# Hybrid layer: RMSNorm, gated convolution, memory cross-attention, windowed attention, output projection

A Trainium2 kernel in Tile, and a series of changes to it. Each change is traced through the code, then its result is given.

The layer runs over eleven token chunks twice, convolution and memory cross-attention first and windowed attention second, and then over 33 token blocks for the output projection with its norm. Weights and activations are split into high and low float32r parts, and `project` sums 24 matmuls into one PSUM tile of tag "z". Attention units are generators that `Pipe` steps in stages during and between projections, so that ScalarE, VectorE and GpSimd work on softmax while TensorE runs the next projection. `Prep` loads, normalises and splits the next chunk during the current one, with the row scales kept in the DRAM tiles `rowd`. The framework derives all semaphores from tile accesses, and each tag's `bufs` decides how many of its tiles can live at once.

## The inputs

The reference program's inputs, by name, type and shape:

~~~text
x_prompt: float32 [1, 4096, 1024]
x_sample: float32 [8, 8, 1024]
mem_prompt: float32 [1, 256, 1024]
cache_win_k: float32 [1, 8, 128, 2, 64]
cache_win_v: float32 [1, 8, 128, 2, 64]
state_conv: float32 [1, 8, 2, 256]
cache_mem_k: float32 [1, 8, 256, 4, 64]
cache_mem_v: float32 [1, 8, 256, 4, 64]
norm_pre: float32 [1, 1024]
norm_post: float32 [1, 1024]
norm_mem: float32 [1, 1024]
w_in: float32 [1, 1024, 2816]
conv_w: float32 [1, 3, 256]
attn_sinks: float32 [1, 8]
w_mem_kv: float32 [1, 1024, 512]
w_out: float32 [1, 1024, 1024]
~~~

## The kernel

This version passes the check below. Parts that the changes do not touch are left out, as marked.

~~~python
from contextlib import ExitStack
import concourse.bass as bass
import concourse.tile as tile
from concourse import mybir
from concourse.masks import make_identity
from concourse._compat import with_exitstack
F32 = mybir.dt.float32
F32R = mybir.dt.float32r
U8 = mybir.dt.uint8
AF = mybir.ActivationFunctionType
ALU = mybir.AluOpType
AX = mybir.AxisListType
P = 128
D = 1024
KT = D // P
HD = 64
NS = 64
NB = 8
N0 = 256
NC = 384
NCH = 11
EPS = 1e-6
SCALE = 0.125
NEG = -3.0e38
def chunk_tokens(c):
    return N0 if c == 0 else NC
def chunk_start(c):
    return 0 if c == 0 else N0 + (c - 1) * NC
def f(ap):
    return ap.bitcast(F32)
@with_exitstack
def hybrid_layer(ctx: ExitStack, tc: tile.TileContext, a: dict):
    nc = tc.nc
    TE, V, S, G, DMA = nc.tensor, nc.vector, nc.scalar, nc.gpsimd, nc.sync
    const = ctx.enter_context(tc.tile_pool(name="const", bufs=1))
    wpool = ctx.enter_context(tc.tile_pool(name="wpool", bufs=12))
    rawpool = ctx.enter_context(tc.tile_pool(name="rawpool", bufs=2))
    tiny = ctx.enter_context(tc.tile_pool(name="tiny", bufs=4))
    ps = ctx.enter_context(tc.tile_pool(name="ps", bufs=1, space=bass.MemoryType.PSUM))
    proj = ctx.enter_context(ExitStack())
    xpool = proj.enter_context(tc.tile_pool(name="xpool", bufs=2, side="right"))
    hpool = proj.enter_context(tc.tile_pool(name="hpool", bufs=20, side="right"))
    def psum(tag, name):
        return ps.tile([P, 512], F32, tag=tag, name=name, bufs={"z": 3, "s": 2, "t": 2}.get(tag, 1))
    ident = const.tile([P, P], F32, name="ident")
    make_identity(nc, ident)
    ones = const.tile([P, 1], F32, name="ones")
    V.memset(ones, 1.0)
    mhalf = const.tile([P, 4], F32, name="mhalf")
    G.memset(mhalf, -0.5)
    gpre = const.tile([P, KT], F32, name="gpre")
    gmem = const.tile([P, KT], F32, name="gmem")
    convw = const.tile([P, 2, 3], F32, name="convw")
    sink = const.tile([P, 8], F32, name="sink")
    nsink = const.tile([P, 8], F32, name="nsink")
    wmask = const.tile([P, 2, P], U8, name="wmask")
    zs = const.tile([P, 14, NS], F32, name="zs")
    mix_s = const.tile([P, 8, NS], F32, name="mix_s")
    rowd = [tc.dram_tile([chunk_tokens(c) + (NS if c == 0 else 0)], F32, name=f"rowd{c}") for c in range(NCH)]
    mixd = [tc.dram_tile([P, 8, chunk_tokens(c)], F32, name=f"mixd{c}") for c in range(NCH)]
    def split(hi, lo, src, hi_engine=S):
        if hi_engine is S:
            S.copy(hi, src)
        else:
            hi_engine.tensor_copy(hi, src)
        V.tensor_tensor(lo, src, f(hi), op=ALU.subtract)
    def load_weight(src, name, rawpool=rawpool):
        w = wpool.tile([P, 2, 1024], F32R, tag="w", name=name)
        for i in range(2):
            cs = slice(512 * i, 512 * i + 512)
            raw = rawpool.tile([P, 512], F32, tag="raw", name=f"{name}r{i}")
            DMA.dma_start(raw, src[:, cs])
            split(w[:, 0, cs], w[:, 1, cs], raw)
        return w
    def prep_load(c, ph):
        ns = NS if c == 0 else 0
        n = ns + chunk_tokens(c)
        xh = []
        for half in range(2):
            t = xpool.tile([P, 4, NC], F32, tag="x", name=f"x{ph}_{c}_{half}")
            src = a["xt0"] if c == 0 else a["xt"][c - 1]
            DMA.dma_start(t[:, :, :n], src[:, 4 * half : 4 * half + 4, :])
            xh.append(t)
        return [xh[k // 4][:, k % 4, :n] for k in range(KT)]
    def col_blocks(c):
        if c == 0:
            return [(32, 0, NS), (0, NS, P), (1, NS + P, P)]
        return [(2 + 3 * (c - 1) + i, i * P, P) for i in range(3)]
    class Prep:
        def __init__(self, c, ph, sqpool=None):
            self.c, self.ph, self.sqpool = c, ph, sqpool
            self.n = (NS if c == 0 else 0) + chunk_tokens(c)
            self.h = []
        def load(self):
            self.x = prep_load(self.c, self.ph)
        def squares(self, ks):
            c, n, x, sqpool = self.c, self.n, self.x, self.sqpool
            for k in ks:
                if k == 0:
                    self.acc = sqpool.tile([P, NC], F32, tag="acc", name=f"acc{c}", bufs=1)
                    S.activation(self.acc[:, :n], x[k], AF.Square)
                else:
                    sq = sqpool.tile([P, NC], F32, tag="sq", name=f"sq{c}_{k}")
                    S.activation(sq[:, :n], x[k], AF.Square)
                    add = V if c == 0 else G
                    add.tensor_tensor(self.acc[:, :n], self.acc[:, :n], sq[:, :n], op=ALU.add)
        def stats(self):
            c = self.c
            ss = psum("z", f"ss{c}")
            blocks = [(off, P) for off in range(0, self.n, P)]
            for i, (off, w) in enumerate(blocks):
                TE.matmul(ss[:w, i : i + 1], self.acc[:, off : off + w], ones, start=True, stop=True)
            self.rms(None, blocks, ss)
        def rms(self, ss, blocks, whole=None):
            c = self.c
            ms = tiny.tile([P, 4], F32, tag="ms", name=f"ms{c}")
            r = tiny.tile([P, 4], F32, tag="r", name=f"r{c}", bufs=2)
            nb = self.n // P
            if whole is not None:
                V.tensor_scalar(ms[:, :nb], whole[:, :nb], 1.0 / D, EPS, op0=ALU.mult, op1=ALU.add)
            else:
                for i, (off, w) in enumerate(blocks):
                    V.tensor_scalar(ms[:w, i : i + 1], ss[i][:w, 0:1], 1.0 / D, EPS, op0=ALU.mult, op1=ALU.add)
            G.tensor_tensor(r[:, :nb], ms[:, :nb], mhalf[:, :nb], op=ALU.pow)
            if len(blocks) > nb:
                G.tensor_tensor(r[:NS, nb : nb + 1], ms[:NS, nb : nb + 1], mhalf[:NS, 0:1], op=ALU.pow)
            DMA.dma_start(rowd[c][self.n % P : self.n].rearrange("(b p) -> p b", p=P), r[:, : self.n // P],
                          allow_slow_non_contiguous=True)
            if c == 0:
                DMA.dma_start(rowd[c][0:NS].rearrange("(p b) -> p b", b=1), r[:NS, self.n // P : self.n // P + 1],
                              allow_slow_non_contiguous=True)
            self.r, self.blocks = r, blocks
        def spread(self):
            if self.c == 0 and self.sqpool is not None:
                self.rb = psum("s", f"rb{self.ph}_{self.c}")
                for i, (off, w) in enumerate(self.blocks):
                    TE.matmul(self.rb[:, off : off + w], self.r[:w, i : i + 1].to_broadcast([w, P]), ident[:w, :w], start=True, stop=True)
            else:
                self.rb = xpool.tile([P, NC], F32, tag="rb", name=f"rb{self.ph}_{self.c}", bufs=1)
                DMA.dma_start(self.rb[:, : self.n], rowd[self.c].partition_broadcast(P))
        def scale(self, ks):
            for k in ks:
                V.scalar_tensor_tensor(self.x[k], self.x[k], gpre[:, k : k + 1], self.rb[:, : self.n], op0=ALU.mult, op1=ALU.mult)
        def split(self, ks):
            n = self.n
            for k in ks:
                hi = hpool.tile([P, NC], F32R, tag="h", name=f"hi{self.ph}_{self.c}_{k}")
                lo = hpool.tile([P, NC], F32R, tag="h", name=f"lo{self.ph}_{self.c}_{k}")
                split(hi[:, :n], lo[:, :n], self.x[k])
                self.h.append((hi[:, :n], lo[:, :n]))
        def rest(self):
            blocks = [(off, P) for off in range(NS, self.n, P)] + [(0, NS)]
            ss = tiny.tile([P, 4], F32, tag="ss0", name="ss0", bufs=1)
            for i, (off, w) in enumerate(blocks):
                S.activation(self.nat[i][:w], self.nat[i][:w], AF.Square, accum_out=ss[:w, i : i + 1])
            self.rms([ss[:, i : i + 1] for i in range(len(blocks))], blocks)
            self.spread()
            for k in range(KT):
                self.scale([k])
                self.split([k])
        def load_rows(self, pool):
            self.nat = []
            for i, src in enumerate((a["x_p"][0:P, :], a["x_p"][P : 2 * P, :], a["x_s"])):
                t = pool.tile([P, D], F32, tag="nat", name=f"nat{i}", bufs=3)
                DMA.dma_start(t[: src.shape[0]], src)
                self.nat.append(t)
    class Pipe:
        def __init__(self):
            self.waiting, self.new, self.first, self.second, self.third = [], [], [], [], []
        def add(self, unit):
            self.waiting.append(unit)
        def start(self):
            self.third, self.second = self.second, self.first
            for u in self.second:
                next(u)
            self.first, self.new = self.new, []
            if self.waiting:
                self.new = [self.waiting.pop(0)]
                next(self.new[0])
        def advance(self):
            for u in self.third:
                next(u, None)
            self.third = []
        def drain(self):
            while self.waiting or self.new or self.first or self.second or self.third:
                self.start()
                self.advance()
    def project(h, w, n, name, mid=None):
        z = psum("z", name)
        i = 0
        for k in range(KT):
            if k == KT // 2 and mid is not None:
                mid()
            whi = w[:, 0, k * P : (k + 1) * P]
            wlo = w[:, 1, k * P : (k + 1) * P]
            for l, r in ((whi, h[k][0]), (whi, h[k][1]), (wlo, h[k][0])):
                TE.matmul(z[:, :n], l, r, start=i == 0, stop=i == 3 * KT - 1)
                i += 1
        return z
    def silu_gate(dst, z, n):
        S.activation(dst, z[:, :n], AF.Tanh, scale=0.5)
        V.scalar_tensor_tensor(dst, dst, 1.0, z[:, :n], op0=ALU.add, op1=ALU.mult)
    def stack_q(q0, q1, z, n):
        S.copy(q0[0:64, :n], z[0:64, :n])
        S.copy(q1[64:128, :n], z[64:128, :n])
        V.tensor_tensor(q0[64:128, :n], z[0:64, :n], f(q0[0:64, :n]), op=ALU.subtract)
        V.tensor_tensor(q1[0:64, :n], z[64:128, :n], f(q1[64:128, :n]), op=ALU.subtract)
    with ExitStack() as px:
        cp = px.enter_context(tc.tile_pool(name="conv", bufs=2))
        sqp = px.enter_context(tc.tile_pool(name="sq", bufs=2))
        prep = Prep(0, "x", sqp)
        with tc.tile_pool(name="first", bufs=12) as first:
            prep.load_rows(first)
            prep.load()
            DMA.dma_start(gpre, a["gpre"])
            wx = [load_weight(a["w_in"][0], "wx0", first)]
            with tc.high_priority():
                prep.rest()
            wx += [load_weight(a["w_in"][i], f"wx{i}", first) for i in range(1, 12)]
            DMA.dma_start(convw, a["convw"])
            DMA.dma_start(gmem, a["gmem"])
            DMA.dma_start(sink, a["sinks"].partition_broadcast(P))
            V.tensor_scalar(nsink, sink, -1.0, None, op0=ALU.mult)
            wmf = first.tile([P, 2, P], F32, tag="raw", name="wmf")
            DMA.dma_start(wmf, a["wmask"])
            G.tensor_copy(wmask, wmf)
        kv = px.enter_context(tc.tile_pool(name="memkv", bufs=1))
        qp = px.enter_context(tc.tile_pool(name="xq", bufs=4))
        gp = px.enter_context(tc.tile_pool(name="xg", bufs=2))
        pp = px.enter_context(tc.tile_pool(name="xp", bufs=2))
        mk = kv.tile([P, 2, 4, 256], F32R, name="mk")
        mv = kv.tile([P, 2, 2, 4, HD], F32R, name="mv")
        def mem_kv():
            acc = [psum("s", f"mem_acc{m}") for m in range(2)]
            sacc = cp.tile([P, NC], F32, tag="tmp", name="msacc", bufs=1)
            for k in range(KT):
                xm = pp.tile([P, 256], F32, tag="p", name=f"xm{k}")
                DMA.dma_start(xm, a["memt"][:, k, :])
                wm = pp.tile([P, 512], F32, tag="pt", name=f"wm{k}", bufs=3)
                DMA.dma_start(wm, a["wmem"][:, k, :])
                if k == 0:
                    S.activation(sacc[:, :256], xm, AF.Square)
                else:
                    sq = sqp.tile([P, NC], F32, tag="sq", name=f"msq{k}")
                    S.activation(sq[:, :256], xm, AF.Square)
                    G.tensor_tensor(sacc[:, :256], sacc[:, :256], sq[:, :256], op=ALU.add)
                V.tensor_scalar(xm, xm, gmem[:, k : k + 1], None, op0=ALU.mult)
                for m in range(2):
                    TE.matmul(acc[m], xm[:, m * P : (m + 1) * P], wm, start=k == 0, stop=k == KT - 1)
            ss = psum("pv", "mem_ss")
            for m in range(2):
                TE.matmul(ss[:, m : m + 1], sacc[:, m * P : (m + 1) * P], ones, start=True, stop=True)
            for m in range(2):
                ms = tiny.tile([P, 4], F32, tag="ms", name=f"mms{m}")
                V.tensor_scalar(ms[:, 0:1], ss[:, m : m + 1], 1.0 / D, EPS, op0=ALU.mult, op1=ALU.add)
                rm = tiny.tile([P, 4], F32, tag="ms", name=f"mrm{m}")
                G.tensor_tensor(rm[:, 0:1], ms[:, 0:1], mhalf[:, 0:1], op=ALU.pow)
                o = pp.tile([P, 512], F32, tag="p", name=f"mkv{m}")
                V.tensor_scalar(o, acc[m], rm[:, 0:1], None, op0=ALU.mult)
                DMA.dma_start(a["o_memk"][m * P : (m + 1) * P, :], o[:, 0:256])
                DMA.dma_start(a["o_memv"][m * P : (m + 1) * P, :], o[:, 256:512])
                for j in range(2):
                    src = o[:, 256 + 128 * j : 384 + 128 * j].rearrange("p (h d) -> p h d", h=2)
                    split(mv[:, m, j, 0:4:3, :], mv[:, m, j, 1:3, :], src)
                t = psum("t", f"mkt{m}")
                for j in range(2):
                    TE.transpose(t[:, j * P : (j + 1) * P], o[:, j * P : (j + 1) * P], ident)
                for h in range(4):
                    j, r = h // 2, (h % 2) * 64
                    src = t[r : r + 64, j * P : (j + 1) * P]
                    for half in range(2):
                        S.copy(mk[half * 64 : half * 64 + 64, 0, h, m * P : (m + 1) * P], src)
                    for half in range(2):
                        V.tensor_tensor(mk[half * 64 : half * 64 + 64, 1, h, m * P : (m + 1) * P], src,
                                        f(mk[r : r + 64, 0, h, m * P : (m + 1) * P]), op=ALU.subtract)
        def xattn_unit(c, h, q, g, off0, nb):
            w = nb * P
            j, hh = h // 2, h % 2
            p = pp.tile([P, 3, 256], F32, tag="p", name=f"xp{c}_{h}")
            mx = tiny.tile([P, 4], F32, tag="mx", name=f"xmx{c}_{h}")
            nm = tiny.tile([P, 4], F32, tag="nm", name=f"xnm{c}_{h}")
            den = tiny.tile([P, 4], F32, tag="den", name=f"xden{c}_{h}")
            rd = tiny.tile([P, 4], F32, tag="rd", name=f"xrd{c}_{h}")
# ... lines 284 to 301 left out
            for kt in range(2):
# ... lines 303 to 305 left out
                pt = pp.tile([P, 2, NC], F32R, tag="pt", name=f"xpt{c}_{h}_{kt}", bufs=3)
# ... lines 307 to 314 left out
        def join(g, o, half, name):
            r, other = slice(half * 64, half * 64 + 64), slice(64 - half * 64, 128 - half * 64)
            tmp = cp.tile([P, NC], F32, tag="tmp", name=f"xtmp{name}", bufs=1)
            t = tmp[r, : o.shape[-1]]
            S.copy(t, o[other])
            V.tensor_tensor(t, o[r], t, op=ALU.add)
            G.tensor_tensor(g, g, t, op=ALU.mult)
        ub_prev = [None, None]
        def conv_stage(c, ct, h, n, ns):
            np_ = n - ns
            z_c = project(h, wx[4 * ct], n, f"zcc{c}_{ct}", pipe.start)
            ub = cp.tile([P, 2 + NC], F32, tag="ub", name=f"ub{c}_{ct}")
            S.copy(ub[:, 2 : 2 + np_], z_c[:, ns:n])
            if ns:
                us = cp.tile([P, NB, 10], F32, tag="us", name=f"us{ct}")
# ... lines 330 to 337 left out
            acc = cp.tile([P, NC], F32, tag="cacc", name=f"cacc{c}_{ct}")
# ... lines 339 to 343 left out
            ub_prev[ct] = tiny.tile([P, 2], F32, tag=f"tail{ct}", name=f"tail{c}_{ct}", bufs=2)
# ... lines 345 to 355 left out
            th = cp.tile([P, NC], F32, tag="th", name=f"cth{c}_{ct}")
# ... lines 357 to 367 left out
        def gates(c, h, n, ns):
            g = gp.tile([P, 2, NC], F32, tag="g", name=f"xg{c}")
            for j in range(2):
                silu_gate(g[:, j, :n], project(h, wx[8 + j], n, f"zmg{c}_{j}", pipe.start), n)
                if j == 1 and ns:
                    V.tensor_copy(zs[:, 12:14, :], g[:, :, :ns])
                yield g
        def queries(c, h, n, ns, g):
            for j in range(2):
                z = project(h, wx[10 + j], n, f"zmq{c}_{j}", pipe.start)
                qs = []
                for i in range(2):
                    qs.append(qp.tile([P, NC], F32R, tag="q", name=f"xq{c}_{j}{i}"))
                stack_q(qs[0], qs[1], z, n)
                if ns:
                    S.copy(zs[:, 10 + j, :], z[:, :ns])
                for i in range(2):
                    pipe.add(xattn_unit(c, 2 * j + i, qs[i], g, ns, (n - ns) // P))
                yield
        def xc_slots(c, h, n, ns):
            def attn():
                for g in gates(c, h, n, ns):
                    yield
                for _ in queries(c, h, n, ns, g):
                    yield
                outs.append((c, g, ns, n))
            conv = [conv_stage(c, ct, h, n, ns) for ct in range(2)]
            order = {0: [conv[0], conv[1], attn()], 1: [conv[0], attn(), conv[1]]}.get(c, [attn(), conv[0], conv[1]])
            for stage in order:
                yield from stage
        outs = []
        for c in range(NCH):
            ns = NS if c == 0 else 0
            n = ns + chunk_tokens(c)
            nxt = Prep(c + 1, "x", sqp) if c + 1 < NCH else Prep(0, "w")
            for slot, _ in enumerate(xc_slots(c, prep.h, n, ns)):
                pipe.advance()
                if slot == 1:
                    nxt.load()
                if slot == 4 and c == 0:
                    mem_kv()
                if nxt.sqpool is not None:
                    if 2 <= slot <= 5:
                        nxt.squares([2 * (slot - 2), 2 * (slot - 2) + 1])
                    if slot == 6:
                        nxt.stats()
                if slot == 7:
                    nxt.spread()
                if slot in (8, 9):
                    nxt.scale(range(4 * (slot - 8), 4 * (slot - 8) + 4))
                if slot == 10:
                    nxt.split(range(KT))
            prep = nxt
            if c > 0:
                pipe.drain()
                for c_, g_, ns_, n_ in outs:
                    DMA.dma_start(mixd[c_][:, 2:4, :], g_[:, :, ns_:n_])
                outs.clear()
    ww = [load_weight(a["w_in"][12 + i], f"ww{i}") for i in range(10)]
    pw = ctx.enter_context(ExitStack())
    if True:
        kp = pw.enter_context(tc.tile_pool(name="wk", bufs=1))
        qp = pw.enter_context(tc.tile_pool(name="wq", bufs=8))
        gp = pw.enter_context(tc.tile_pool(name="wg", bufs=2))
        vp_ = pw.enter_context(tc.tile_pool(name="wv", bufs=7))
        pp = pw.enter_context(tc.tile_pool(name="wp", bufs=2))
        negs = kp.tile([P, 2, P], F32, name="negs")
# ... lines 435 to 437 left out
        def window_unit(b, off, boff, kvh, qs, kst, g, vt, vt_prev):
            first = b == 0
            sm = pp.tile([P, 4, P], F32, tag="sm", name=f"sm{b}_{kvh}")
            for half in range(2):
                s = psum("s", f"ws{b}_{kvh}_{half}")
                s3 = s.rearrange("p (h k) -> p h k", h=2)
                for hh in range(2):
                    for part in range(2):
                        TE.matmul(s3[:, hh, :], qs[2 * (2 * half + hh) + kvh][:, off : off + P],
                                  kst[:, 2 * kvh + part, boff : boff + 2 * P], start=part == 0, stop=part == 1)
                S.copy(sm[:, 2 * half : 2 * half + 2, :], s3[:, :, P : 2 * P])
                V.copy_predicated(sm[:, 2 * half : 2 * half + 2, :], wmask, negs if first else s3[:, :, 0:P])
            mx = tiny.tile([P, 4], F32, tag="mx", name=f"wmx{b}_{kvh}")
            V.tensor_reduce(mx, sm, axis=AX.X, op=ALU.max)
            nm = tiny.tile([P, 4], F32, tag="nm", name=f"wnm{b}_{kvh}")
            V.scalar_tensor_tensor(nm, mx, -SCALE, nsink[:, 4 * kvh : 4 * kvh + 4], op0=ALU.mult, op1=ALU.min)
            es = tiny.tile([P, 4], F32, tag="es", name=f"wes{b}_{kvh}")
            V.tensor_tensor(es, nm, sink[:, 4 * kvh : 4 * kvh + 4], op=ALU.add)
            S.activation(es, es, AF.Exp)
            den = tiny.tile([P, 4], F32, tag="den", name=f"wden{b}_{kvh}")
            for hh in range(4):
                S.activation(sm[:, hh, :], sm[:, hh, :], AF.Exp, bias=nm[:, hh : hh + 1], scale=SCALE,
                             accum_out=den[:, hh : hh + 1])
            V.tensor_tensor(den, den, es, op=ALU.add)
            rd = tiny.tile([P, 4], F32, tag="rd", name=f"wrd{b}_{kvh}")
            V.reciprocal(rd, den)
            V.tensor_scalar(rd, rd, 0.5, None, op0=ALU.mult)
            V.tensor_tensor(sm, sm, rd.unsqueeze(2).to_broadcast([P, 4, P]), op=ALU.mult)
            yield 1
            t = psum("t", f"wt{b}_{kvh}")
            for hh in range(4):
                TE.transpose(t[:, hh * P : (hh + 1) * P], sm[:, hh, :], ident)
            pt = pp.tile([P, 2, 4, P], F32R, tag="pt", name=f"wpt{b}_{kvh}")
            t3 = t.rearrange("p (h q) -> p h q", h=4)
            split(pt[:, 0], pt[:, 1], t3)
            steps = []
            if not first:
                pv = pp.tile([P, 2, 4, P], F32R, tag="pv", name=f"wpv{b}_{kvh}")
                for part in range(2):
                    G.affine_select(pv[:, part], f(pt[:, part]), pattern=[[0, 4], [-1, P]], compare_op=ALU.is_gt, fill=0.0,
                                    base=0, channel_multiplier=1)
                steps += [(vt_prev, pv[:, 0]), (vt_prev, pv[:, 1])]
            for part in range(2):
                G.affine_select(pt[:, part], f(pt[:, part]), pattern=[[0, 4], [1, P]], compare_op=ALU.is_ge, fill=0.0,
                                base=0, channel_multiplier=-1)
            steps += [(vt, pt[:, 0]), (vt, pt[:, 1])]
            yield 1
            o = psum("pv", f"wo{b}_{kvh}")
# ... lines 486 to 489 left out
            tmp = pp.tile([P, 512], F32, tag="tmp", name=f"wtmp{b}_{kvh}")
# ... lines 491 to 495 left out
        for c in range(NCH):
# ... lines 497 to 501 left out
            kst = wpool.tile([P, 2, 1024], F32R, tag="w", name=f"kst{c}").rearrange("p a (b k) -> p (a b) k", b=2)
# ... lines 503 to 509 left out
            for kvh in range(2):
# ... lines 511 to 514 left out
                for half in range(2):
                    V.tensor_tensor(kst[half * 64 : half * 64 + 64, 2 * kvh + 1, P : P + m], src,
                                    f(kst[kvh * 64 : kvh * 64 + 64, 2 * kvh, P : P + m]), op=ALU.subtract)
            if ns:
                S.copy(zs[:, 4, :], z[:, :ns])
            if last:
                kl = pp.tile([P, P], F32, tag="tmp", name="kl")
# ... lines 522 to 525 left out
            vT = pp.tile([P, NC], F32, tag="tmp", name=f"vT{c}")
            S.copy(vT[:, :n], z[:, :n])
            if ns:
                V.tensor_copy(zs[:, 5, :], vT[:, :ns])
            if last:
                DMA.dma_start(a["o_vp"], vT[:, n - P : n])
            pipe.advance()
            vts = []
            g = gp.tile([P, 4, NC], F32, tag="g", name=f"wg{c}")
            for j in range(4):
                z = project(h, ww[2 + j], n, f"zag{c}_{j}", pipe.start)
                silu_gate(g[:, j, :n], z, n)
                pipe.advance()
                if j == 0:
                    for b, off, w in col_blocks(c):
                        if w == P:
                            t = psum("t", f"vtp{b}")
                            TE.transpose(t[:, 0:P], vT[:, off : off + P], ident)
                            vt = vp_.tile([P, 4, HD], F32R, tag="v", name=f"vt{b}")
                            split(vt[:, 0:4:3, :], vt[:, 1:3, :], t[:, 0:P].rearrange("p (h d) -> p h d", h=2))
                            vts.append(vt)
                if j == 1 and nxt is not None:
                    nxt.load()
                    nxt.spread()
            if ns:
                V.tensor_copy(zs[:, 6:10, :], g[:, :, :ns])
            qs = []
            for j in range(4):
                if j == 3 and nxt is not None:
                    nxt.split(range(KT))
                z = project(h, ww[6 + j], n, f"zq{c}_{j}", pipe.start if j < 3 else None)
                q0 = qp.tile([P, NC], F32R, tag="q", name=f"wq{c}_{j}0")
                q1 = qp.tile([P, NC], F32R, tag="q", name=f"wq{c}_{j}1")
                stack_q(q0, q1, z, n)
                qs += [q0, q1]
                if ns:
                    S.copy(zs[:, j, :], z[:, :ns])
                if nxt is not None and j < 3:
                    nxt.scale([(0, 1, 2), (3, 4, 5), (6, 7)][j])
                if j < 3:
                    pipe.advance()
                if j == 2:
                    pipe.drain()
                    if done is not None:
                        done()
            i = 0
            for b, off, w in col_blocks(c):
                if w == P:
                    for kvh in range(2):
                        pipe.add(window_unit(b, off, off - ns, kvh, qs, kst, g, vts[i], v_prev[0]))
                    v_prev[0] = vts[i]
                    i += 1
            def done(c=c, g=g, ns=ns, n=n):
                DMA.dma_start(mixd[c][:, 4:8, :], g[:, :, ns:n])
            prep = nxt
    proj.close()
    wo = [load_weight(a["w_out"][k], f"wo{k}") for k in range(KT)]
    if True:
        yps = [ctx.enter_context(tc.tile_pool(name=f"yp{i}", bufs=1, side="right")) for i in range(2)]
        yc = ctx.enter_context(tc.tile_pool(name="yc", bufs=1, side="right"))
        gpost = yc.tile([P, D], F32, name="gpost")
        DMA.dma_start(gpost, a["gpost"].partition_broadcast(P))
        def y_block(b, i, pipe=None):
            yp = yps[i % 2]
            if b == 32:
                m, raw = NS, mix_s
                xsrc, dst = a["x_s"], a["o_ys"]
            else:
                m = P
                c = 0 if b < 2 else 1 + (b - 2) // 3
                off = b * P - chunk_start(c)
                raw = yp.tile([P, 8, P], F32, tag="mix", name=f"mix{b}")
                DMA.dma_start(raw, mixd[c][:, :, off : off + P])
                xsrc, dst = a["x_p"][b * P : (b + 1) * P, :], a["o_yp"][b * P : (b + 1) * P, :]
            hi = yp.tile([P, 8, P], F32R, tag="mhi", name=f"mhi{b}")
            lo = yp.tile([P, 8, P], F32R, tag="mlo", name=f"mlo{b}")
            split(hi[:, :, :m], lo[:, :, :m], raw)
            xr = yp.tile([P, D], F32, tag="xr", name=f"xr{b}")
            DMA.dma_start(xr[:m], xsrc)
            st = tiny.tile([P, 4], F32, tag="ms", name=f"yst{b}")
            y = []
            yn = yp.tile([P, D], F32, tag="yn", name=f"yn{b}")
            for half in range(2):
                acc = psum("z" if i < 6 or i % 2 == 0 else "s", f"y{b}_{half}")
                cs = slice(half * 512, half * 512 + 512)
                j = 0
                for k in range(KT):
                    if k == KT // 2 and pipe is not None:
                        pipe.start()
                    for l, r in ((hi, 0), (lo, 0), (hi, 1)):
                        TE.matmul(acc[:m], l[:, k, :m], wo[k][:, r, cs], start=j == 0, stop=j == 3 * KT - 1)
                        j += 1
                S.activation(yn[:m, cs], acc[:m], AF.Square, accum_out=st[:m, half : half + 1])
                y.append(acc)
                if pipe is not None:
                    pipe.advance()
            V.tensor_tensor(st[:m, 2:3], st[:m, 0:1], st[:m, 1:2], op=ALU.add)
            V.tensor_scalar(st[:m, 2:3], st[:m, 2:3], 1.0 / D, EPS, op0=ALU.mult, op1=ALU.add)
            G.tensor_tensor(st[:m, 3:4], st[:m, 2:3], mhalf[:m, 0:1], op=ALU.pow)
            for half in range(2):
                cs = slice(half * 512, half * 512 + 512)
                V.scalar_tensor_tensor(yn[:m, cs], y[half][:m], st[:m, 3:4], gpost[:m, cs], op0=ALU.mult, op1=ALU.mult)
                add = V if i == 32 else G
                add.tensor_tensor(yn[:m, cs], yn[:m, cs], xr[:m, cs], op=ALU.add)
                if i == 32:
                    DMA.dma_start(dst[:, cs], yn[:m, cs])
            if i < 32:
                DMA.dma_start(dst, yn[:m])
        def transpose_to(dst, srcs, name):
            t = psum("t", name)
            off = 0
            for s_, r in srcs:
                TE.transpose(t[:r, off : off + P], s_, ident)
                off += P
            S.copy(dst, t[: srcs[0][1], :off])
        def sample_mem(sp):
            km = sp.tile([P, 2, NB, 256], F32, name="skm")
            vm = sp.tile([P, 2, NB, 256], F32, name="svm")
# ... lines 644 to 646 left out
            qb = sp.tile([P, 2, NB, 32], F32, name="sqm")
# ... lines 648 to 660 left out
            mx = tiny.tile([P, 4], F32, tag="mx", name="smmx")
            V.tensor_reduce(mx[:, 0:2], s3, axis=AX.X, op=ALU.max)
            nm = tiny.tile([P, 4], F32, tag="nm", name="smnm")
            V.tensor_scalar(nm[:, 0:2], mx[:, 0:2], -SCALE, None, op0=ALU.mult)
            den = tiny.tile([P, 4], F32, tag="den", name="smden")
            p = sp.tile([P, 2, 256], F32, name="smp")
            for i in range(2):
                S.activation(p[:, i, :], s3[:, i, :], AF.Exp, bias=nm[:, i : i + 1], scale=SCALE, accum_out=den[:, i : i + 1])
            rd = tiny.tile([P, 4], F32, tag="rd", name="smrd")
# ... lines 670 to 672 left out
            pt = sp.tile([P, 2, 2, P], F32, name="smpt")
# ... lines 674 to 682 left out
            on = sp.tile([P, 2, 256], F32, name="smon")
# ... lines 684 to 695 left out
        def sample_window(sp):
            kc = sp.tile([P, NB, P], F32, name="skc")
            vc = sp.tile([P, NB, P], F32, name="svc")
            DMA.dma_start(kc, a["cwk"])
            DMA.dma_start(vc, a["cwv"])
            msk = sp.tile([P, 4, 192], U8, name="smask")
            neg = sp.tile([P, 4, 192], F32, name="sneg")
            DMA.dma_start(neg, a["smask"])
            G.tensor_copy(msk, neg)
            scol = sp.tile([P, 2], F32, name="scol")
# ... lines 706 to 708 left out
            qb = sp.tile([P, NB, 64], F32, name="sqw")
# ... lines 710 to 715 left out
            vn = sp.tile([64, P], F32, name="svn")
            transpose_to(vn, [(zs[:, 5, :], 64)], "svnt")
            sm = sp.tile([P, 4, 192], F32, name="ssm")
# ... lines 719 to 730 left out
            mx = tiny.tile([P, 4], F32, tag="mx", name="swmx")
            V.tensor_reduce(mx, sm, axis=AX.X, op=ALU.max)
            nm = tiny.tile([P, 4], F32, tag="nm", name="swnm")
            V.tensor_scalar(nm, mx, -SCALE, scol[:, 1:2], op0=ALU.mult, op1=ALU.min)
            es = tiny.tile([P, 4], F32, tag="es", name="swes")
            S.activation(es, nm, AF.Exp, bias=scol[:, 0:1])
            den = tiny.tile([P, 4], F32, tag="den", name="swden")
# ... lines 738 to 740 left out
            rd = tiny.tile([P, 4], F32, tag="rd", name="swrd")
# ... lines 742 to 744 left out
            pt = sp.tile([P, 4, P], F32, name="swpt")
            transpose_to(pt.rearrange("p a b -> p (a b)"), [(sm[:, i, 0:P], P) for i in range(4)], "swt0")
            ptn = sp.tile([64, 4, P], F32, name="swptn")
# ... lines 748 to 763 left out
        for i in range(33):
# ... lines 765 to 768 left out
            if i == 8:
                with tc.tile_pool(name="smem", bufs=1) as pool:
                    sample_mem(pool)
            if i == 12:
                with tc.tile_pool(name="swin", bufs=1) as pool:
                    sample_window(pool)
            y_block(i if i < 24 else (32 if i == 24 else i - 1), i, pipe if i < 5 else None)
_OUTS = {
# ... lines 777 to 780 left out
def _layout(np, i):
    x_p = i["x_prompt"][0]
    x_s = i["x_sample"].reshape(64, 1024)
    def tr(x):
        return x.T.reshape(8, 128, -1).transpose(1, 0, 2)
# ... lines 786 to 812 left out
    o["sinkcol"] = np.tile(np.repeat(i["attn_sinks"][0], 8), 2).reshape(128, 1)
# ... lines 814 to 832 left out
def kernel(**inputs):
# ... lines 834 to 841 left out
    for name, arr in lay.items():
        arrays[f"in_{name}"] = arr
        args[name] = nc.dram_tensor(f"in_{name}", arr.shape, _mybir.dt.from_np(arr.dtype), kind="ExternalInput").ap()
    for name, shape in _OUTS.items():
        args[name] = nc.dram_tensor(name, shape, _mybir.dt.float32, kind="ExternalOutput").ap()
# ... lines 847 to 851 left out
    def new_rows(i):
        return kn[:, i].reshape(2, 64, 8, 8).transpose(2, 3, 0, 1)
# ... lines 854 to 868 left out
~~~

## The check

Each version is built for the chip and then run in the instruction-level simulator with its race detector on. The run must end, and the outputs must be finite and agree with the reference within bounds. A version can fail by a data race (a PSUM bank conflict among them), a semaphore race, a deadlock, NaN or inf, wrong values, a read of memory that it has not written, or a refusal by the build. The simulator fills memory that was never written with NaN and refuses most reads of bytes that still belong to an earlier tile. Tile gives a tile its slot at its first write; tiles of one tag take their slots in the order in which the code first writes them, while other ready work may be reordered; a deadlock over slots is found when the kernel is built.

## Change 1, to the kernel above

~~~diff
--- before.py
+++ after.py
@@ -38,8 +38,8 @@
     tiny = ctx.enter_context(tc.tile_pool(name="tiny", bufs=4))
     ps = ctx.enter_context(tc.tile_pool(name="ps", bufs=1, space=bass.MemoryType.PSUM))
     proj = ctx.enter_context(ExitStack())
+    hpool = proj.enter_context(tc.tile_pool(name="hpool", bufs=20, side="right"))
     xpool = proj.enter_context(tc.tile_pool(name="xpool", bufs=2, side="right"))
-    hpool = proj.enter_context(tc.tile_pool(name="hpool", bufs=20, side="right"))
     def psum(tag, name):
         return ps.tile([P, 512], F32, tag=tag, name=name, bufs={"z": 3, "s": 2, "t": 2}.get(tag, 1))
     ident = const.tile([P, P], F32, name="ident")
@@ -148,22 +148,23 @@
                 lo = hpool.tile([P, NC], F32R, tag="h", name=f"lo{self.ph}_{self.c}_{k}")
                 split(hi[:, :n], lo[:, :n], self.x[k])
                 self.h.append((hi[:, :n], lo[:, :n]))
-        def rest(self):
-            blocks = [(off, P) for off in range(NS, self.n, P)] + [(0, NS)]
-            ss = tiny.tile([P, 4], F32, tag="ss0", name="ss0", bufs=1)
-            for i, (off, w) in enumerate(blocks):
-                S.activation(self.nat[i][:w], self.nat[i][:w], AF.Square, accum_out=ss[:w, i : i + 1])
-            self.rms([ss[:, i : i + 1] for i in range(len(blocks))], blocks)
+        def rest(self, sqpool):
+            n = self.n
+            blocks = [(off, P) for off in range(NS, n, P)] + [(0, NS)]
+            ss = [psum("z", f"ss0_{i}") for i in range(len(blocks))]
+            for k in range(KT):
+                sq = sqpool.tile([P, NC], F32, tag="sq", name=f"sq0_{k}", bufs=4)
+                if k % 2 == 0:
+                    S.activation(sq[:, :n], self.x[k], AF.Square)
+                else:
+                    V.tensor_tensor(sq[:, :n], self.x[k], self.x[k], op=ALU.mult)
+                for i, (off, w) in enumerate(blocks):
+                    TE.matmul(ss[i][:w, 0:1], sq[:, off : off + w], ones, start=k == 0, stop=k == KT - 1)
+            self.rms(ss, blocks)
             self.spread()
             for k in range(KT):
                 self.scale([k])
                 self.split([k])
-        def load_rows(self, pool):
-            self.nat = []
-            for i, src in enumerate((a["x_p"][0:P, :], a["x_p"][P : 2 * P, :], a["x_s"])):
-                t = pool.tile([P, D], F32, tag="nat", name=f"nat{i}", bufs=3)
-                DMA.dma_start(t[: src.shape[0]], src)
-                self.nat.append(t)
     class Pipe:
         def __init__(self):
             self.waiting, self.new, self.first, self.second, self.third = [], [], [], [], []
@@ -209,13 +210,12 @@
         cp = px.enter_context(tc.tile_pool(name="conv", bufs=2))
         sqp = px.enter_context(tc.tile_pool(name="sq", bufs=2))
         prep = Prep(0, "x", sqp)
+        prep.load()
         with tc.tile_pool(name="first", bufs=12) as first:
-            prep.load_rows(first)
-            prep.load()
+            wx = [load_weight(a["w_in"][0], "wx0", first)]
             DMA.dma_start(gpre, a["gpre"])
-            wx = [load_weight(a["w_in"][0], "wx0", first)]
             with tc.high_priority():
-                prep.rest()
+                prep.rest(first)
             wx += [load_weight(a["w_in"][i], f"wx{i}", first) for i in range(1, 12)]
             DMA.dma_start(convw, a["convw"])
             DMA.dma_start(gmem, a["gmem"])
@@ -232,7 +232,7 @@
         mv = kv.tile([P, 2, 2, 4, HD], F32R, name="mv")
         def mem_kv():
             acc = [psum("s", f"mem_acc{m}") for m in range(2)]
-            sacc = cp.tile([P, NC], F32, tag="tmp", name="msacc", bufs=1)
+            sacc = sqp.tile([P, NC], F32, tag="acc", name="msacc", bufs=1)
             for k in range(KT):
                 xm = pp.tile([P, 256], F32, tag="p", name=f"xm{k}")
                 DMA.dma_start(xm, a["memt"][:, k, :])
@@ -404,8 +404,6 @@
                 pipe.advance()
                 if slot == 1:
                     nxt.load()
-                if slot == 4 and c == 0:
-                    mem_kv()
                 if nxt.sqpool is not None:
                     if 2 <= slot <= 5:
                         nxt.squares([2 * (slot - 2), 2 * (slot - 2) + 1])
@@ -413,6 +411,8 @@
                         nxt.stats()
                 if slot == 7:
                     nxt.spread()
+                    if c == 0:
+                        mem_kv()
                 if slot in (8, 9):
                     nxt.scale(range(4 * (slot - 8), 4 * (slot - 8) + 4))
                 if slot == 10:
@@ -581,12 +581,11 @@
     proj.close()
     wo = [load_weight(a["w_out"][k], f"wo{k}") for k in range(KT)]
     if True:
-        yps = [ctx.enter_context(tc.tile_pool(name=f"yp{i}", bufs=1, side="right")) for i in range(2)]
+        yp = ctx.enter_context(tc.tile_pool(name="yp", bufs=2, side="right"))
         yc = ctx.enter_context(tc.tile_pool(name="yc", bufs=1, side="right"))
         gpost = yc.tile([P, D], F32, name="gpost")
         DMA.dma_start(gpost, a["gpost"].partition_broadcast(P))
         def y_block(b, i, pipe=None):
-            yp = yps[i % 2]
             if b == 32:
                 m, raw = NS, mix_s
                 xsrc, dst = a["x_s"], a["o_ys"]
@@ -597,11 +596,11 @@
                 raw = yp.tile([P, 8, P], F32, tag="mix", name=f"mix{b}")
                 DMA.dma_start(raw, mixd[c][:, :, off : off + P])
                 xsrc, dst = a["x_p"][b * P : (b + 1) * P, :], a["o_yp"][b * P : (b + 1) * P, :]
+            xr = yp.tile([P, D], F32, tag="xr", name=f"xr{b}")
+            DMA.dma_start(xr[:m], xsrc)
             hi = yp.tile([P, 8, P], F32R, tag="mhi", name=f"mhi{b}")
             lo = yp.tile([P, 8, P], F32R, tag="mlo", name=f"mlo{b}")
             split(hi[:, :, :m], lo[:, :, :m], raw)
-            xr = yp.tile([P, D], F32, tag="xr", name=f"xr{b}")
-            DMA.dma_start(xr[:m], xsrc)
             st = tiny.tile([P, 4], F32, tag="ms", name=f"yst{b}")
             y = []
             yn = yp.tile([P, D], F32, tag="yn", name=f"yn{b}")
~~~

The change computes the first chunk's sums of squares with matmuls, moves mem_kv after spread with sacc in tag "acc", and reorders pools and y_block tiles. Two things are to be checked: whether the three ss tiles can hold their "z" slots through all KT steps until rms reads them, and whether the last read of acc1 in stats comes before the first write of msacc.

Chunk 0 has `n` = 64 + 256 = 320 columns, so `blocks` holds (64, 128), (192, 128) and (0, 64). That makes three ss tiles, and "z" has three slots. Each tile is a whole bank, and the Trainium skill's PSUM page confines the clearing by a group's first matmul to its own bank, so the three groups accumulate side by side. Until `self.rms(ss, blocks)` reads them no other "z" tile is needed: `spread` puts rb in "s", and the first `project` needs the h that `rest` makes after `rms`.

acc1 is written by `nxt.squares` at slots 2 to 5 and last read by the matmuls of `stats` at slot 6. `mem_kv()` now follows `nxt.spread()` at slot 7, so msacc comes after those reads. It still precedes every `xattn_unit`: chunk 0 runs `attn()` last, `queries` owns its last two slots, and `nxt.split` needs a slot 10 to exist. In tag "sq" all of sq1_1 to sq1_7 also come ahead of msq1, so acc1 is completed without anything from `mem_kv`. The next tile of "acc" belongs to the following chunk, behind the `mem_ss` matmuls that read msacc last.

Verdict: it passes the check.

Result: the version passed the check.

## Change 2, to the kernel above

~~~diff
--- before.py
+++ after.py
@@ -72,7 +72,7 @@
             DMA.dma_start(raw, src[:, cs])
             split(w[:, 0, cs], w[:, 1, cs], raw)
         return w
-    def prep_load(c, ph):
+    def prep_load(c, ph, between=None):
         ns = NS if c == 0 else 0
         n = ns + chunk_tokens(c)
         xh = []
@@ -81,6 +81,8 @@
             src = a["xt0"] if c == 0 else a["xt"][c - 1]
             DMA.dma_start(t[:, :, :n], src[:, 4 * half : 4 * half + 4, :])
             xh.append(t)
+            if half == 0 and between is not None:
+                between()
         return [xh[k // 4][:, k % 4, :n] for k in range(KT)]
     def col_blocks(c):
         if c == 0:
@@ -91,8 +93,8 @@
             self.c, self.ph, self.sqpool = c, ph, sqpool
             self.n = (NS if c == 0 else 0) + chunk_tokens(c)
             self.h = []
-        def load(self):
-            self.x = prep_load(self.c, self.ph)
+        def load(self, between=None):
+            self.x = prep_load(self.c, self.ph, between)
         def squares(self, ks):
             c, n, x, sqpool = self.c, self.n, self.x, self.sqpool
             for k in ks:
@@ -209,11 +211,12 @@
         cp = px.enter_context(tc.tile_pool(name="conv", bufs=2))
         sqp = px.enter_context(tc.tile_pool(name="sq", bufs=2))
         prep = Prep(0, "x", sqp)
-        with tc.tile_pool(name="first", bufs=12) as first:
+        kv = px.enter_context(tc.tile_pool(name="memkv", bufs=1))
+        with tc.tile_pool(name="first", bufs=8) as first:
             prep.load_rows(first)
-            prep.load()
+            wx = []
+            prep.load(lambda: wx.append(load_weight(a["w_in"][0], "wx0", first)))
             DMA.dma_start(gpre, a["gpre"])
-            wx = [load_weight(a["w_in"][0], "wx0", first)]
             with tc.high_priority():
                 prep.rest()
             wx += [load_weight(a["w_in"][i], f"wx{i}", first) for i in range(1, 12)]
@@ -224,20 +227,22 @@
             wmf = first.tile([P, 2, P], F32, tag="raw", name="wmf")
             DMA.dma_start(wmf, a["wmask"])
             G.tensor_copy(wmask, wmf)
-        kv = px.enter_context(tc.tile_pool(name="memkv", bufs=1))
-        qp = px.enter_context(tc.tile_pool(name="xq", bufs=4))
-        gp = px.enter_context(tc.tile_pool(name="xg", bufs=2))
-        pp = px.enter_context(tc.tile_pool(name="xp", bufs=2))
+        pm = ExitStack()
+        mem = pm.enter_context(tc.tile_pool(name="mem", bufs=2))
+        mem_in = []
+        for k in range(KT):
+            xm = mem.tile([P, 256], F32, tag="xm", name=f"xm{k}", bufs=KT)
+            DMA.dma_start(xm, a["memt"][:, k, :])
+            wm = mem.tile([P, 512], F32, tag="wm", name=f"wm{k}", bufs=KT)
+            DMA.dma_start(wm, a["wmem"][:, k, :])
+            mem_in.append((xm, wm))
         mk = kv.tile([P, 2, 4, 256], F32R, name="mk")
         mv = kv.tile([P, 2, 2, 4, HD], F32R, name="mv")
         def mem_kv():
             acc = [psum("s", f"mem_acc{m}") for m in range(2)]
             sacc = cp.tile([P, NC], F32, tag="tmp", name="msacc", bufs=1)
             for k in range(KT):
-                xm = pp.tile([P, 256], F32, tag="p", name=f"xm{k}")
-                DMA.dma_start(xm, a["memt"][:, k, :])
-                wm = pp.tile([P, 512], F32, tag="pt", name=f"wm{k}", bufs=3)
-                DMA.dma_start(wm, a["wmem"][:, k, :])
+                xm, wm = mem_in[k]
                 if k == 0:
                     S.activation(sacc[:, :256], xm, AF.Square)
                 else:
@@ -255,7 +260,7 @@
                 V.tensor_scalar(ms[:, 0:1], ss[:, m : m + 1], 1.0 / D, EPS, op0=ALU.mult, op1=ALU.add)
                 rm = tiny.tile([P, 4], F32, tag="ms", name=f"mrm{m}")
                 G.tensor_tensor(rm[:, 0:1], ms[:, 0:1], mhalf[:, 0:1], op=ALU.pow)
-                o = pp.tile([P, 512], F32, tag="p", name=f"mkv{m}")
+                o = mem.tile([P, 512], F32, tag="o", name=f"mkv{m}")
                 V.tensor_scalar(o, acc[m], rm[:, 0:1], None, op0=ALU.mult)
                 DMA.dma_start(a["o_memk"][m * P : (m + 1) * P, :], o[:, 0:256])
                 DMA.dma_start(a["o_memv"][m * P : (m + 1) * P, :], o[:, 256:512])
@@ -404,8 +409,12 @@
                 pipe.advance()
                 if slot == 1:
                     nxt.load()
-                if slot == 4 and c == 0:
+                if slot == 5 and c == 0:
                     mem_kv()
+                    pm.close()
+                    qp = px.enter_context(tc.tile_pool(name="xq", bufs=4))
+                    gp = px.enter_context(tc.tile_pool(name="xg", bufs=2))
+                    pp = px.enter_context(tc.tile_pool(name="xp", bufs=2))
                 if nxt.sqpool is not None:
                     if 2 <= slot <= 5:
                         nxt.squares([2 * (slot - 2), 2 * (slot - 2) + 1])
@@ -531,19 +540,19 @@
                 DMA.dma_start(a["o_vp"], vT[:, n - P : n])
             pipe.advance()
             vts = []
+            blocks = [x for x in col_blocks(c) if x[2] == P]
             g = gp.tile([P, 4, NC], F32, tag="g", name=f"wg{c}")
             for j in range(4):
                 z = project(h, ww[2 + j], n, f"zag{c}_{j}", pipe.start)
                 silu_gate(g[:, j, :n], z, n)
                 pipe.advance()
-                if j == 0:
-                    for b, off, w in col_blocks(c):
-                        if w == P:
-                            t = psum("t", f"vtp{b}")
-                            TE.transpose(t[:, 0:P], vT[:, off : off + P], ident)
-                            vt = vp_.tile([P, 4, HD], F32R, tag="v", name=f"vt{b}")
-                            split(vt[:, 0:4:3, :], vt[:, 1:3, :], t[:, 0:P].rearrange("p (h d) -> p h d", h=2))
-                            vts.append(vt)
+                if j < len(blocks):
+                    b, off, _ = blocks[j]
+                    t = psum("t", f"vtp{b}")
+                    TE.transpose(t[:, 0:P], vT[:, off : off + P], ident)
+                    vt = vp_.tile([P, 4, HD], F32R, tag="v", name=f"vt{b}")
+                    split(vt[:, 0:4:3, :], vt[:, 1:3, :], t[:, 0:P].rearrange("p (h d) -> p h d", h=2))
+                    vts.append(vt)
                 if j == 1 and nxt is not None:
                     nxt.load()
                     nxt.spread()
~~~

The change preloads mem_kv's inputs into a mem pool closed at slot 5, where qp, gp and pp are then opened, and spreads the vt transposes over the gate projections. Two things are to be checked: whether vT can keep its "tmp" slot until its last transpose while window units write wtmp, and whether nothing traced before slot 5 uses qp, gp or pp.

vT takes one of the two "tmp" slots, and its transposes now follow gates j = 0, 1 and 2. From its write to the last of them there are four `pipe.advance()` calls, and `third` holds at most one unit each time, so at most four wtmp tiles are written. Each is local to a unit that `advance` then drops, so they pass through the other slot in turn. Those units belong to the previous chunk, with its qs, g and vts, and do not wait for the last transpose of this vT. `blocks` has two or three entries, so `vts` is full before units index it.

`gates`, `queries` and `xattn_unit` draw on gp, qp and pp, and all hang on `attn()`, which `order` puts last for c = 0. `attn()` yields four times. `nxt.split(range(KT))` at slot 10 fills the next h, so there are at least eleven slots, and the convolution stages own at least slots 0 to 6. `mem_kv` itself now uses `mem`, which closes after it in slot 5 as the latest pool opened.

Verdict: it passes the check.

Result: the version passed the check.

## Change 3, to the kernel above

~~~diff
--- before.py
+++ after.py
@@ -107,23 +107,18 @@
         def stats(self):
             c = self.c
             ss = psum("z", f"ss{c}")
-            blocks = [(off, P) for off in range(0, self.n, P)]
+            blocks = [(off, P) for off in range(self.n % P, self.n, P)]
+            if c == 0:
+                blocks.append((0, NS))
             for i, (off, w) in enumerate(blocks):
                 TE.matmul(ss[:w, i : i + 1], self.acc[:, off : off + w], ones, start=True, stop=True)
-            self.rms(None, blocks, ss)
-        def rms(self, ss, blocks, whole=None):
-            c = self.c
             ms = tiny.tile([P, 4], F32, tag="ms", name=f"ms{c}")
             r = tiny.tile([P, 4], F32, tag="r", name=f"r{c}", bufs=2)
-            nb = self.n // P
-            if whole is not None:
-                V.tensor_scalar(ms[:, :nb], whole[:, :nb], 1.0 / D, EPS, op0=ALU.mult, op1=ALU.add)
-            else:
-                for i, (off, w) in enumerate(blocks):
-                    V.tensor_scalar(ms[:w, i : i + 1], ss[i][:w, 0:1], 1.0 / D, EPS, op0=ALU.mult, op1=ALU.add)
-            G.tensor_tensor(r[:, :nb], ms[:, :nb], mhalf[:, :nb], op=ALU.pow)
-            if len(blocks) > nb:
-                G.tensor_tensor(r[:NS, nb : nb + 1], ms[:NS, nb : nb + 1], mhalf[:NS, 0:1], op=ALU.pow)
+            for w, cs in ((P, slice(0, self.n // P)), (NS, slice(self.n // P, len(blocks)))):
+                if cs.start == cs.stop:
+                    continue
+                V.tensor_scalar(ms[:w, cs], ss[:w, cs], 1.0 / D, EPS, op0=ALU.mult, op1=ALU.add)
+                G.tensor_tensor(r[:w, cs], ms[:w, cs], mhalf[:w, cs], op=ALU.pow)
             DMA.dma_start(rowd[c][self.n % P : self.n].rearrange("(b p) -> p b", p=P), r[:, : self.n // P],
                           allow_slow_non_contiguous=True)
             if c == 0:
@@ -132,7 +127,7 @@
             self.r, self.blocks = r, blocks
         def spread(self):
             if self.c == 0 and self.sqpool is not None:
-                self.rb = psum("s", f"rb{self.ph}_{self.c}")
+                self.rb = psum("z", f"rb{self.ph}_{self.c}")
                 for i, (off, w) in enumerate(self.blocks):
                     TE.matmul(self.rb[:, off : off + w], self.r[:w, i : i + 1].to_broadcast([w, P]), ident[:w, :w], start=True, stop=True)
             else:
@@ -149,11 +144,8 @@
                 split(hi[:, :n], lo[:, :n], self.x[k])
                 self.h.append((hi[:, :n], lo[:, :n]))
         def rest(self):
-            blocks = [(off, P) for off in range(NS, self.n, P)] + [(0, NS)]
-            ss = tiny.tile([P, 4], F32, tag="ss0", name="ss0", bufs=1)
-            for i, (off, w) in enumerate(blocks):
-                S.activation(self.nat[i][:w], self.nat[i][:w], AF.Square, accum_out=ss[:w, i : i + 1])
-            self.rms([ss[:, i : i + 1] for i in range(len(blocks))], blocks)
+            self.squares(range(KT))
+            self.stats()
             self.spread()
             for k in range(KT):
                 self.scale([k])
~~~

The change has rest call squares and stats, folds rms into stats, and puts the first chunk's rb in PSUM tag "z". Two things are to be checked: whether the columns and rows of ss, ms and r match blocks for the first chunk, including its NS-wide block, and whether rb can hold a "z" slot until its last scale without blocking ss or project.

For chunk 0 `self.n` is 320 and `self.n % P` is 64, so `blocks` is (64, 128), (192, 128), then (0, 64). The matmuls write `ss[:128, 0:1]`, `ss[:128, 1:2]` and `ss[:64, 2:3]`. All three share a bank, but by the Trainium skill's PSUM page a starting matmul clears status bits and leaves data, so earlier columns survive. The loop then takes columns 0 to 1 on 128 rows and column 2 on 64, for ms and r alike, so only written parts are read. Later chunks have 384 columns: columns 0 to 2 on 128 rows, and the second slice is empty. For chunk 0 `spread` pairs `r[:w, i : i + 1]` with block i, the same columns.

Tag "z" has three slots. ss0 leaves its slot once ms is computed, and rb holds one until `self.scale([7])`. The scales read only x, gpre and rb, so they need no further "z" tile. The first `project` still has a slot for its z, and its last steps need h[7], which is split after that scale. rb therefore leaves without waiting for any projection.

Verdict: it passes the check.

Result: the version passed the check.

## Change 4, on top of change 1

~~~diff
--- before.py
+++ after.py
@@ -462,7 +462,7 @@
             rd = tiny.tile([P, 4], F32, tag="rd", name=f"wrd{b}_{kvh}")
             V.reciprocal(rd, den)
             V.tensor_scalar(rd, rd, 0.5, None, op0=ALU.mult)
-            V.tensor_tensor(sm, sm, rd.unsqueeze(2).to_broadcast([P, 4, P]), op=ALU.mult)
+            G.tensor_tensor(sm, sm, rd.unsqueeze(2).to_broadcast([P, 4, P]), op=ALU.mult)
             yield 1
             t = psum("t", f"wt{b}_{kvh}")
             for hh in range(4):
@@ -531,6 +531,13 @@
                 DMA.dma_start(a["o_vp"], vT[:, n - P : n])
             pipe.advance()
             vts = []
+            for b, off, w in col_blocks(c):
+                if w == P:
+                    t = psum("t", f"vtp{b}")
+                    TE.transpose(t[:, 0:P], vT[:, off : off + P], ident)
+                    vt = vp_.tile([P, 4, HD], F32R, tag="v", name=f"vt{b}")
+                    split(vt[:, 0:4:3, :], vt[:, 1:3, :], t[:, 0:P].rearrange("p (h d) -> p h d", h=2))
+                    vts.append(vt)
             g = gp.tile([P, 4, NC], F32, tag="g", name=f"wg{c}")
             for j in range(4):
                 z = project(h, ww[2 + j], n, f"zag{c}_{j}", pipe.start)
~~~

The change moves the scaling of sm by rd to GpSimd and adds a loop making vt tiles before the gate projections, alongside the loop under j == 0. Two things are to be checked: whether GpSimd can reach both operands of the sm multiply, and whether all vt tiles written per chunk, with those pending window units still read, can be served by the seven slots of tag "v".

sm is a tile of the SBUF pool `wp` and rd one of `tiny`; the PSUM scores were already merged into sm by `S.copy` and `V.copy_predicated`. The Trainium skill's GPSIMD Engine Reference denies GpSimd PSUM but not SBUF, so the multiply is legal.

The loop under `if j == 0` stays, so chunk 2 writes vt5 to vt7 twice. After the first loop vt1 (block 2's `vt_prev`), vt2 to vt4 and vt5 to vt7 all have pending readers, which fills seven slots. The second vt5 is the eighth and needs vt1, which both units of block 2 read in their third stage.

Gates and queries use `ww[2]` to `ww[9]`, so two projections and gate 0 give at most three starts before the second loop. Block 2's second unit is popped at the second start and writes wt2_1 at the fourth. In tag "t" wt2_1 therefore follows three repeated vtp tiles. Two of these hold both "t" slots, waiting for `split` into vt tiles without a slot; the third waits, wt2_1 stands behind it, and vt1 is never released.

Verdict: it deadlocks.

Result: the version deadlocked.

~~~text
DeadlockException: Deadlock detected!
Tile wo1r0_14527 (needed by I-14528, InstDMACopy from kernel.py::72) is waiting for a slot of tag 'raw' of pool 'rawpool' (bufs=2); all of that tag's slots are held by wo0r0_14518, wo0r1_14522.
Tile xw_4_0_9299 (needed by I-9300, InstDMACopy from kernel.py::82) is waiting for a slot of tag 'x' of pool 'xpool' (bufs=2); all of that tag's slots are held by xw_3_0_8603, xw_3_1_8605.
Tile kst3_8989 (needed by I-9047, InstTensorCopy from kernel.py::506) is waiting for a slot of tag 'w' of pool 'wpool' (bufs=12); all of that tag's slots are held by kst1_7715, kst2_8293, ww0_7240, ww1_7249, ww2_7258, ww3_7267, ww4_7276, ww5_7285, ww6_7294, ww7_7303, ww8_7312, ww9_7321.
[cut]
~~~
